# Output projection cut into nine pieces with a halved last tile, a 640/384 split of the final scaling, and restated slots for the weight splits

A Trainium2 kernel in raw Bass, reviewed for correctness before it was run.

## The reference

~~~python
import jax, jax.numpy as jnp
from jax import lax
import numpy as np
D_MODEL = 1024
BATCH = 1
SEQ = 512
DEPTH = 1
ATT_HEADS = 8
ATT_HEAD_DIM = 64
ATT_WIDTH = ATT_HEADS * ATT_HEAD_DIM
ROPE_FRACTION_DIV = 4
ATT_ROPE_DIM = ATT_HEAD_DIM // ROPE_FRACTION_DIV
ROPE_THETA = 500000.0
IDX_HEADS = 4
IDX_DIM = 64
IDX_ROPE_DIM = IDX_DIM // ROPE_FRACTION_DIV
TOPK_MAX = 256
Q_BLOCK = 128
RET_HEADS = 4
RET_QK_DIM = 64
RET_V_DIM = 128
RET_QK_WIDTH = RET_HEADS * RET_QK_DIM
RET_V_WIDTH = RET_HEADS * RET_V_DIM
RET_CHUNK = 128
RET_THETA = 10000.0
MIX_WIDTH = ATT_WIDTH + RET_V_WIDTH
SPLITS = (ATT_WIDTH, ATT_WIDTH, ATT_WIDTH, ATT_WIDTH,
          IDX_HEADS * IDX_DIM, IDX_DIM, IDX_HEADS,
          RET_QK_WIDTH, RET_QK_WIDTH, RET_V_WIDTH, RET_V_WIDTH)
IN_WIDTH = 4 * ATT_WIDTH + IDX_HEADS * IDX_DIM + IDX_DIM + IDX_HEADS + 2 * RET_QK_WIDTH + 2 * RET_V_WIDTH
EPS = 1e-6
kernel_name = "hymba_dsa_retention_gated_layer"
def rms_norm(x, g):
    xf = x.astype(jnp.float32)
    y = xf * lax.rsqrt(jnp.mean(xf * xf, axis=-1, keepdims=True) + EPS)
    return (y * g.astype(jnp.float32)).astype(x.dtype)
def rotary(x, pos, rot_dim, theta):
    half = rot_dim // 2
    inv = 1.0 / (theta ** (jnp.arange(half, dtype=jnp.float32) / half))
    ang = pos.astype(jnp.float32)[:, None] * inv[None, :]
    cos = jnp.cos(ang)[:, None, :]
    sin = jnp.sin(ang)[:, None, :]
    xr = x[..., :rot_dim].astype(jnp.float32)
    x1, x2 = xr[..., :half], xr[..., half:]
    rot = jnp.concatenate([x1 * cos - x2 * sin, x2 * cos + x1 * sin], axis=-1).astype(x.dtype)
    return jnp.concatenate([rot, x[..., rot_dim:]], axis=-1)
def dsa_attention(q, k, v, q_idx, k_idx, w_idx, topk):
    B, S, H, hd = q.shape
    n_blocks = S // Q_BLOCK
    s_pos = jnp.arange(S)
    k_idx_f = k_idx.astype(jnp.float32)
    def block(i):
        start = i * Q_BLOCK
        qb = lax.dynamic_slice_in_dim(q, start, Q_BLOCK, axis=1)
        qib = lax.dynamic_slice_in_dim(q_idx, start, Q_BLOCK, axis=1)
        wb = lax.dynamic_slice_in_dim(w_idx, start, Q_BLOCK, axis=1)
        t = start + jnp.arange(Q_BLOCK)
        logits = jnp.einsum('bqhd,bsd->bqhs', qib.astype(jnp.float32), k_idx_f) * (IDX_DIM ** -0.5)
        score = jnp.einsum('bqh,bqhs->bqs', wb.astype(jnp.float32) * (IDX_HEADS ** -0.5),
                           jax.nn.relu(logits))
        causal = s_pos[None, :] <= t[:, None]
        score = jnp.where(causal[None], score, -jnp.inf)
        _, sel = lax.top_k(score, topk)
        valid = sel <= t[None, :, None]
        kg = jax.vmap(lambda kb, ib: kb[ib])(k, sel)
        vg = jax.vmap(lambda vb, ib: vb[ib])(v, sel)
        att = jnp.einsum('bqhd,bqkhd->bhqk', qb.astype(jnp.float32),
                         kg.astype(jnp.float32)) * (hd ** -0.5)
        att = jnp.where(valid[:, None], att, -jnp.inf)
        p = jax.nn.softmax(att, axis=-1)
        out = jnp.einsum('bhqk,bqkhd->bqhd', p, vg.astype(jnp.float32))
        return out.astype(q.dtype)
    outs = lax.map(block, jnp.arange(n_blocks))
    return outs.transpose(1, 0, 2, 3, 4).reshape(B, S, H, hd)
def retention(q, k, v):
    B, S, H, dk = q.shape
    dv = v.shape[-1]
    C = RET_CHUNK
    N = S // C
    gamma = 1.0 - 2.0 ** (-5.0 - jnp.arange(H, dtype=jnp.float32))
    log_g = jnp.log(gamma)
    qf = q.astype(jnp.float32).reshape(B, N, C, H, dk)
    kf = (k.astype(jnp.float32) * (dk ** -0.5)).reshape(B, N, C, H, dk)
    vf = v.astype(jnp.float32).reshape(B, N, C, H, dv)
    idx = jnp.arange(C, dtype=jnp.float32)
    diff = idx[:, None] - idx[None, :]
    decay = jnp.where(diff[None] >= 0,
                      jnp.exp(log_g[:, None, None] * jnp.maximum(diff, 0.0)[None]), 0.0)
    scores = jnp.einsum('bnihd,bnjhd->bnhij', qf, kf) * decay[None, None]
    inner = jnp.einsum('bnhij,bnjhe->bnihe', scores, vf)
    zeta = jnp.exp(log_g[:, None] * (C - 1.0 - idx)[None, :])
    kv = jnp.einsum('bnjhd,hj,bnjhe->bnhde', kf, zeta, vf)
    g_chunk = jnp.exp(log_g * C)[None, :, None, None]
    def step(state, kv_n):
        return state * g_chunk + kv_n, state
    _, r_prev = lax.scan(step, jnp.zeros((B, H, dk, dv), jnp.float32), kv.transpose(1, 0, 2, 3, 4))
    r_prev = r_prev.transpose(1, 0, 2, 3, 4)
    xi = jnp.exp(log_g[:, None] * (idx + 1.0)[None, :])
    cross = jnp.einsum('bnihd,hi,bnhde->bnihe', qf, xi, r_prev)
    out = (inner + cross).reshape(B, S, H, dv)
    out = out * lax.rsqrt(jnp.mean(out * out, axis=-1, keepdims=True) + EPS)
    return out.astype(q.dtype)
def setup_inputs(seed: int = 0) -> dict:
    key = jax.random.key(seed)
    kx, kg, kin, kout, kf = jax.random.split(key, 5)
    x = jax.random.normal(kx, (BATCH, SEQ, D_MODEL), jnp.float32)
    norm_gain = 1.0 + 0.02 * jax.random.normal(kg, (DEPTH, D_MODEL), jnp.float32)
    w_in = jax.random.normal(kin, (DEPTH, D_MODEL, IN_WIDTH), jnp.float32) * (D_MODEL ** -0.5)
    w_out = jax.random.normal(kout, (DEPTH, MIX_WIDTH, D_MODEL), jnp.float32) * (MIX_WIDTH ** -0.5)
    final_gain = 1.0 + 0.02 * jax.random.normal(kf, (D_MODEL,), jnp.float32)
    return {"x": x, "norm_gain": norm_gain, "w_in": w_in, "w_out": w_out, "final_gain": final_gain}
def reference(x, norm_gain, w_in, w_out, final_gain):
    B, S, _ = x.shape
    pos = jnp.arange(S)
    topk = min(TOPK_MAX, S // 4)
    split_points = np.cumsum(SPLITS)[:-1].tolist()
    h = x
    for layer in range(DEPTH):
        u = rms_norm(h, norm_gain[layer])
        z = jnp.einsum('bsd,de->bse', u, w_in[layer])
        (q_a, k_a, v_a, g_a, q_i, k_i, w_i, q_r, k_r, v_r, g_r) = jnp.split(z, split_points, axis=-1)
        q_a = rotary(q_a.reshape(B, S, ATT_HEADS, ATT_HEAD_DIM), pos, ATT_ROPE_DIM, ROPE_THETA)
        k_a = rotary(k_a.reshape(B, S, ATT_HEADS, ATT_HEAD_DIM), pos, ATT_ROPE_DIM, ROPE_THETA)
        v_a = v_a.reshape(B, S, ATT_HEADS, ATT_HEAD_DIM)
        q_i = rotary(q_i.reshape(B, S, IDX_HEADS, IDX_DIM), pos, IDX_ROPE_DIM, ROPE_THETA)
        k_i = rotary(k_i.reshape(B, S, 1, IDX_DIM), pos, IDX_ROPE_DIM, ROPE_THETA)[:, :, 0, :]
        y_a = dsa_attention(q_a, k_a, v_a, q_i, k_i, w_i, topk).reshape(B, S, ATT_WIDTH)
        y_a = y_a * jax.nn.silu(g_a)
        q_r = rotary(q_r.reshape(B, S, RET_HEADS, RET_QK_DIM), pos, RET_QK_DIM, RET_THETA)
        k_r = rotary(k_r.reshape(B, S, RET_HEADS, RET_QK_DIM), pos, RET_QK_DIM, RET_THETA)
        v_r = v_r.reshape(B, S, RET_HEADS, RET_V_DIM)
        y_r = retention(q_r, k_r, v_r).reshape(B, S, RET_V_WIDTH)
        y_r = y_r * jax.nn.silu(g_r)
        mix = jnp.concatenate([y_a, y_r], axis=-1)
        h = h + jnp.einsum('bse,ed->bsd', mix, w_out[layer])
    return rms_norm(h, final_gain)
_drawn_inputs = setup_inputs
def setup_inputs(seed=0):
    import zlib
    import numpy as np
    out = dict(_drawn_inputs(seed))
    spreads = {}
    factors = {'norm_gain': 2.987, 'final_gain': 2.874}
    for name, (base, spread) in spreads.items():
        noise = np.random.default_rng([zlib.crc32(name.encode()), seed]).standard_normal(out[name].shape)
        drawn = base * np.exp(spread * noise) if base else spread * noise
        out[name] = __import__('jax').numpy.asarray(drawn.astype(out[name].dtype))
    for name, factor in factors.items():
        out[name] = (out[name] * factor).astype(out[name].dtype)
    return out
~~~

## The kernel before

This version passed the check below.

Parts that the change does not touch are left out, as marked.

~~~python
from contextlib import ExitStack
import numpy as np
import concourse.bass as bass
from concourse import mybir
F32 = mybir.dt.float32
F32R = mybir.dt.float32r
ALU = mybir.AluOpType
ACT = mybir.ActivationFunctionType
P = 128
SEQ, D_MODEL = 512, 1024
MT = SEQ // P
KT = D_MODEL // P
HEADS, HD = 8, 64
ATT_W = HEADS * HD
IDX_HEADS, IDX_DIM = 4, 64
ROPE_HALF = HD // 4 // 2
ROPE_THETA = 500000.0
TOPK = min(256, SEQ // 4)
RH, RQK, RV = 4, 64, 128
RET_THETA = 10000.0
RET_HALF = RQK // 2
EPS = 1e-6
MASKED = -1e30
TAKEN = -3e38
NEVER = -2e38
IDX_W = IDX_HEADS * IDX_DIM + IDX_DIM + IDX_HEADS
BASE = 4 * ATT_W
CHUNKS = [("idx", BASE, IDX_W), ("q", 0, ATT_W), ("k", ATT_W, ATT_W), ("v", 2 * ATT_W, ATT_W),
# ... lines 29 to 32 left out
NCH = len(CHUNKS)
CW = 512
OUT_CH = D_MODEL // CW
KH = KT // 2
KQ = 2
QS = KT // KQ
UNITS = QS * (NCH + OUT_CH)
RAW, RING = 3, 6
GROUPS = NCH * MT
OUT_GROUPS = OUT_CH * MT
C_V, C_RQK, C_RV, C_RG, C_AG = 3, 4, 5, 6, 7
ATT0 = MT * C_RQK
PAIRS = HEADS // 2
STEPS = MT * PAIRS
RET0 = MT * C_RG
TOPK0 = 5
ROUNDS = TOPK // 8
WARM_UP = 7
TAB = {}
# ... lines 52 to 57 left out
TAB_W = _at
def tables():
    t = np.zeros((P, TAB_W), np.float32)
    def put(name, a):
        lo, hi = TAB[name]
        t[:, lo:hi] = np.asarray(a, np.float32).reshape(P, hi - lo)
    def rope(half, theta):
        inv = np.float32(1.0) / (np.float32(theta) ** (np.arange(half, dtype=np.float32) / np.float32(half)))
        ang = (np.arange(SEQ, dtype=np.float32)[:, None] * inv[None, :]).astype(np.float32).astype(np.float64)
        c = np.cos(ang).reshape(MT, P, half).transpose(1, 0, 2)
        s = np.sin(ang).reshape(MT, P, half).transpose(1, 0, 2)
        return c, np.stack([-s, s], axis=2)
    c, s = rope(ROPE_HALF, ROPE_THETA)
    put("att_cos", c), put("att_sin", s)
# ... lines 72 to 82 left out
    put("causal", np.where(i[None, :] <= i[:, None], 0.0, MASKED))
    return t
def unit_source(u, w_in, w_out):
    c = u // QS
    if c < NCH:
        _, c0, w = CHUNKS[c]
        src = w_in[0]
    else:
        c0, w, src = CW * (c - NCH), CW, w_out[0]
    k0 = KQ * (u % QS)
    return src[k0 * P:(k0 + KQ) * P, c0:c0 + w].rearrange("(k p) c -> p k c", p=P), w
def splits_at(slot):
    u = QS * (slot // MT + 1)
    beside = {1: [u], 2: [u + 1], 3: [u + 2, u + 3]} if slot < MT else {0: [u], 1: [u + 1], 3: [u + 2, u + 3]}
    return [x for x in beside.get(slot % MT, []) if x < UNITS]
def steps_before_mix(m):
    return min(STEPS, GROUPS - 2 + m - ATT0)
def block_split_at(slot):
    if slot == ATT0 - 3:
        return 0
    s = slot + 1 - ATT0
    return s // PAIRS if 0 < s < STEPS and s % PAIRS == 0 else None
def rounds_at(slot):
    done = 0
    for g in range(TOPK0, slot + 1):
        n = min(4 if g <= 8 else 3 if g <= 12 else 2, ROUNDS * (MT - 1) - done)
        done += n
    return range(done - n, done) if slot >= TOPK0 else range(0)
def transposed(g):
    c = g // MT
    if g < 0 or g >= GROUPS or c not in (0, 1, 2, C_RQK):
        return None
    return g if c < 3 else g - MT
def hymba_layer(nc, x, norm_gain, w_in, w_out, final_gain, table, out):
    with ExitStack() as ctx:
        def sb(name, shape, dt=F32):
            return ctx.enter_context(nc.sbuf_tensor(name, shape, dt))
        def sem(name):
            return ctx.enter_context(nc.semaphore(name))
# ... lines 122 to 125 left out
        xT_lo = sb("xT_lo", [P, KT, SEQ], F32R)
        w_raw = sb("w_raw", [P, RAW, KQ * CW])
        w_hi = sb("w_hi", [P, RING, KQ * CW], F32R)
        w_lo = sb("w_lo", [P, RING, KQ * CW], F32R)
        with nc.sbuf_tensor("k_stack", [P, HEADS, SEQ], F32R) as k_stack:
            pass
        x_h = sb("x_h", [P, MT, D_MODEL])
        x_in, h_out = x_h, x_h
        qT = sb("qT", [P, PAIRS, SEQ])
        q_hl = sb("q_hl", [P, HEADS, P], F32R)
        q_lh = sb("q_lh", [P, HEADS, P], F32R)
        with nc.sbuf_tensor("idx_stack", [P, IDX_HEADS + 2, SEQ], F32R) as idx_stack:
# ... lines 138 to 142 left out
        kz = sb("kz", [P, MT, RH * RQK])
        zt = sb("zt", [P, 2, CW])
        w_idx = sb("w_idx", [P, MT, IDX_HEADS])
        keys = [None] + [sb(f"keys{b}", [P, (b + 1) * P]) for b in range(1, MT)]
# ... lines 147 to 150 left out
        mix = sb("mix", [P, MT, 2 * ATT_W])
        th = sb("th", [P, CW])
        tmp = sb("tmp", [P, CW])
        rope_a, rope_b = th, tmp
        junk = sb("junk", [P, CW])
        st_sb = sb("st_sb", [P, RH * P])
        state = zt[:, :, :].rearrange("p n (a e) -> p n a e", a=2)
        small = sb("small", [P, 128])
        gain_rows = st_sb[0:KT, 0:P]
        gain = small[:, 0:8]
        ssq, rstd, half_rstd = small[:, 8:12], small[:, 12:16], small[:, 16:20]
        row_max = small[:, 20:22]
        neg_max = small[:, 22:24]
        den = small[:, 24:40].rearrange("p (b h) -> p b h", b=2)
        rden, acoef = small[:, 40:48], small[:, 48:56]
        ret_ms, ret_r, rcoef = small[:, 56:60], small[:, 60:64], small[:, 64:68]
        out_ms, out_ms1, out_rstd = small[:, 68:76], small[:, 76:80], small[:, 80:84]
        minus_half, ms_eps = small[:, 84:88], small[:, 88:92]
        x_again = retT[:, 0:4, :]
        fgain = retT[:, 4:6, :].rearrange("p a c -> p (a c)")
        bank = [ctx.enter_context(nc.psum_tensor(f"bank{i}", [P, 512], F32)) for i in range(8)]
        proj_ps, score_ps, trans_ps, att_ps, mid_ps = bank[0:2], bank[2:4], bank[4:6], bank[6], bank[7]
        idx_ps = bank[2:6]
        warm_up_zero, x0_left, tab_in, x_loaded, gain_in = sem("warm_up_zero"), sem("x0_left"), sem("tab_in"), [sem(f"x_in{m}") for m in range(MT)], sem("gain_in")
        raw_in = [sem(f"raw_in{i}") for i in range(RAW)]
        again_in, fgain_in, stored = [sem(f"again_in{i}") for i in range(4)], sem("fgain_in"), sem("stored")
        ident_zero, ident_done = sem("ident_zero"), sem("ident_done")
        gain_t, gain_ok, xt_done, xhi_done, xlo_done = (sem(n) for n in ("gain_t", "gain_ok", "xt_done", "xhi_done", "xlo_done"))
        warmed, sq_even, sq_odd, minus_half_done, rstd_done, hrstd_done = (sem(n) for n in ("warmed", "sq_even", "sq_odd", "minus_half_done", "rstd_done", "hrstd_done"))
        whi_done, wlo_done, w_used, proj_done = sem("whi_done"), sem("wlo_done"), sem("w_used"), sem("proj_done")
        z_done, w_idx_done = sem("z_done"), sem("w_idx_done")
        rope_step, rope_done, t_done, t_evac, qx_done = (sem(n) for n in ("rope_step", "rope_done", "t_done", "t_evac", "qx_done"))
        idx_lo_done, idx_mm, relu_done, score_step, round_step, mask_done = (sem(n) for n in ("idx_lo_done", "idx_mm", "relu_done", "score_step", "round_step", "mask_done"))
        klo_done, q_hi_done, q_lo_done, qk_done, max_done, negmax_done, exp_done = (sem(n) for n in ("klo_done", "q_hi_done", "q_lo_done", "qk_done", "max_done", "negmax_done", "exp_done"))
        pt_done, pt_evac, pv_done, att_step, y_att_psum, att_mixed = (sem(n) for n in ("pt_done", "pt_evac", "pv_done", "att_step", "y_att_psum", "att_mixed"))
        tanh_done, rgate_done, agate_psum = (sem(n) for n in ("tanh_done", "rgate_done", "agate_psum"))
        state_zeroed, st_mm, st_evac, kv_mm, state_step, ret_mm, ret_sq, ret_step, y_ret_psum, ret_mixed = (
            sem(n) for n in ("state_zeroed", "st_mm", "st_evac", "kv_mm", "state_step", "ret_mm", "ret_sq", "ret_step", "y_ret_psum", "ret_mixed"))
        mixT_mm, mixhi_done, mixlo_done = sem("mixT_mm"), sem("mixhi_done"), sem("mixlo_done")
        h_added, h_gained, h_sq, h_step, left_ready, right_ready = (
            sem(n) for n in ("h_added", "h_gained", "h_sq", "h_step", "left_ready", "right_ready"))
        def T(name):
            lo, hi = TAB[name]
            return tab[:, lo:hi]
        def x_part(m):
            return KQ if m == 0 else KH
        def x_parts(m, k):
            return (0 if m == 0 else KT // KQ + 2 * (m - 1)) + k // x_part(m) + 1
        def x_ps(m, k):
            b = {0: 2, 1: 6, 2: 2, 3: 4}[m] + k // x_part(m)
            return bank[b][:, (k % x_part(m)) * P:(k % x_part(m) + 1) * P]
        block = ctx.enter_context(nc.Block())
        def cols(b):
            return (b + 1) * P
        @block.sync
        def _(sp):
            def load_x(m):
                sp.dma_start(x_in[:, m, :], x[0, m * P:(m + 1) * P, :]).then_inc(x_loaded[m], 16)
            sp.dma_start(gain_rows, norm_gain[0].rearrange("(k p) -> k p", p=P)).then_inc(gain_in, 16)
            sp.dma_start(x_in[:, 0, 0:CW], x[0, 0:P, 0:CW]).then_inc(x0_left, 16)
            sp.dma_start(x_in[:, 0, CW:], x[0, 0:P, CW:]).then_inc(x_loaded[0], 16)
            for u in range(UNITS):
                src, w = unit_source(u, w_in, w_out)
                if u >= RAW:
                    sp.wait_ge(wlo_done, u - RAW + 1)
                dst = w_raw[:, u % RAW, :].rearrange("p (k c) -> p k c", k=KQ)[:, :, 0:w]
                sp.dma_start(dst, src).then_inc(raw_in[u % RAW], 16)
                if u == 1:
                    load_x(1)
                if u == QS - 1:
                    load_x(2)
                    load_x(3)
                    sp.dma_start(tab[:, :], table).then_inc(tab_in, 16)
            sp.wait_ge(ret_mm, MT)
            sp.dma_start(x_again[:, 0, :], x[0, 0:P, 0:CW]).then_inc(again_in[0], 16)
            sp.dma_start(fgain, final_gain.rearrange("(a d) -> a d", a=1).broadcast_to([P, D_MODEL])).then_inc(fgain_in, 16)
            for i in range(1, OUT_GROUPS):
                n, m = i // MT, i % MT
                if i >= 4:
                    sp.wait_ge(h_gained, i - 3)
                    sp.wait_ge(h_sq, i - 3)
                sp.dma_start(x_again[:, i % 4, :], x[0, m * P:(m + 1) * P, n * CW:(n + 1) * CW]).then_inc(again_in[i % 4], 16)
            for m in range(MT):
                for n in range(2):
                    sp.wait_ge(right_ready if n else left_ready, m + 1)
                    sp.dma_start(out[0, m * P:(m + 1) * P, n * CW:(n + 1) * CW],
                                 h_out[:, m, n * CW:(n + 1) * CW]).then_inc(stored, 16)
            sp.wait_ge(stored, 16 * 2 * MT)
        @block.tensor
        def _(pe):
            pe.wait_ge(warm_up_zero, 1)
            for i in range(WARM_UP):
                pe.matmul(proj_ps[0][:, 0:P], th[:, 0:P], th[:, 0:P], start=True, stop=True)
            pe.wait_ge(ident_done, 1)
            pe.wait_ge(gain_in, 16)
            pe.transpose(mid_ps[:, 0:KT], gain_rows, ident[0:KT, 0:KT]).then_inc(gain_t, 1)
            def transpose_x(m):
                pe.wait_ge(x_loaded[m] if m else x0_left, 16)
                for k in range(KT):
                    if m == 0 and k == KH:
                        pe.wait_ge(x_loaded[0], 16)
                    if k == 0 and m == 1:
                        pe.wait_ge(gain_ok, 1)
                    if k == 0 and m >= 2:
                        pe.wait_ge(xlo_done, KT)
                    mm = pe.transpose(x_ps(m, k), x_in[:, m, k * P:(k + 1) * P], ident)
                    if k % x_part(m) == x_part(m) - 1:
                        mm.then_inc(xt_done, 1)
            transpose_x(0)
            def proj(g, q):
                c, m = g // MT, g % MT
                u, w = QS * c + q, CHUNKS[c][2] if c < NCH else CW
                if q == 0:
                    if 2 <= g < MT * C_RG + 2:
                        pe.wait_ge(z_done, g - 1)
                    elif MT * C_RG + 2 <= g < MT * C_AG + 2:
                        pe.wait_ge(rgate_done, g - 2 - MT * C_RG + 1)
                    elif MT * C_AG + 2 <= g < GROUPS + 2:
                        pe.wait_ge(agate_psum, g - 2 - MT * C_AG + 1)
                    elif g >= GROUPS + 2:
                        pe.wait_ge(h_added, g - 2 - GROUPS + 1)
                    if g >= GROUPS:
                        pe.wait_ge(mixlo_done, 2 * (m + 1))
                if g < MT:
                    pe.wait_ge(xlo_done, KT * g + KQ * (q + 1))
                pe.wait_ge(wlo_done, u + 1)
                o = proj_ps[g % 2][:, 0:w]
                hi = w_hi[:, u % RING, :].rearrange("p (k c) -> p k c", k=KQ)
                lo = w_lo[:, u % RING, :].rearrange("p (k c) -> p k c", k=KQ)
                for kk in range(KQ):
                    k = KQ * q + kk
                    xh, xl = (t[:, k, m * P:(m + 1) * P] for t in (xT_hi, xT_lo))
                    first, last = k == 0, k == KT - 1
                    pe.matmul(o, xh, hi[:, kk, 0:w], start=first, stop=False)
                    pe.matmul(o, xh, lo[:, kk, 0:w], start=False, stop=False)
                    mm = pe.matmul(o, xl, hi[:, kk, 0:w], start=False, stop=last)
                if q == QS - 1:
                    mm.then_inc(proj_done, 1)
                elif m == MT - 1:
                    mm.then_inc(w_used, 1)
            def transpose_group(g):
                i = transposed(g)
                if i is None:
                    return
                pe.wait_ge(rope_done, i + 1)
                if i == 0:
# ... lines 297 to 302 left out
                for j in range(3 if g < MT else 4):
                    mm = pe.transpose(mid_ps[:, j * P:(j + 1) * P], zt[:, g % 2, j * P:(j + 1) * P], ident)
                mm.then_inc(t_done, 1)
            def index_logits(b):
                pe.wait_ge(idx_lo_done, b + 1)
                for h in range(IDX_HEADS):
# ... lines 309 to 313 left out
                    q, o = idx_q[:, h, b * P:(b + 1) * P], idx_ps[h][:, 0:cols(b)]
                    pe.matmul(o, q, idx_kh[:, 0:cols(b)], start=True, stop=False)
                    pe.matmul(o, q, idx_kl[:, 0:cols(b)], start=False, stop=True).then_inc(idx_mm, 1)
            def values(s):
                b, p = s // PAIRS, s % PAIRS
                if p == 0 and b >= 1:
                    pe.wait_ge(y_att_psum, b)
                for hh in range(2):
                    h = 2 * p + hh
                    pe.wait_ge(pt_evac, 2 * s + hh + 1)
                    for j in range(b + 1):
                        mm = pe.matmul(att_ps[:, h * HD:(h + 1) * HD], probT[:, hh, j * P:(j + 1) * P],
                                       v_att[:, j, h * HD:(h + 1) * HD], start=(j == 0), stop=(j == b))
                mm.then_inc(pv_done, 1)
            def transpose_probs(s):
                b = s // PAIRS
                for hh in range(2):
# ... lines 331 to 336 left out
                    for j in range(b + 1):
                        mm = pe.transpose(trans_ps[hh][:, j * P:(j + 1) * P], prob[:, hh, j * P:(j + 1) * P], ident)
                    mm.then_inc(pt_done, 1)
            def scores(s):
                b, p = s // PAIRS, s % PAIRS
                pe.wait_ge(klo_done, MT)
                pe.wait_ge(q_lo_done, b + 1)
                for hh in range(2):
# ... lines 345 to 348 left out
                    h, o = 2 * p + hh, score_ps[hh][:, 0:cols(b)]
                    pe.matmul(o, q_hl[:, h, :], k_stack[:, h, 0:cols(b)], start=True, stop=False)
                    pe.matmul(o, q_lh[:, h, :], k_stack[:, h, 0:cols(b)], start=False, stop=True).then_inc(qk_done, 1)
            def ret_scores(n, hh):
                r = slice(64 * hh, 64 * hh + 64)
                if hh:
                    pe.wait_ge(st_mm, 2 * n + 1)
# ... lines 356 to 359 left out
                for h in (hh, hh + 2):
                    mm = pe.matmul(mid_ps[:, h * P:(h + 1) * P], krT[r, h // 2, n * P:(n + 1) * P],
                                   qrT[r, h // 2, n * P:(n + 1) * P], start=True, stop=True)
                mm.then_inc(st_mm, 1)
            def ret_kv(n):
                pe.wait_ge(st_evac, n + 1)
                for h in range(RH):
                    r = 64 * (h % 2)
                    mm = pe.matmul(mid_ps[r:r + 64, (h // 2) * RV:(h // 2 + 1) * RV],
                                   kz[:, n, h * RQK:(h + 1) * RQK], v_ret[:, n, h * RV:(h + 1) * RV],
                                   start=True, stop=True)
                mm.then_inc(kv_mm, 1)
            def ret_out(n):
                pe.wait_ge(st_evac, n + 1)
                pe.wait_ge(state_step, RH * min(n + 1, MT - 1))
                for p in range(2):
# ... lines 376 to 378 left out
                    for h in (2 * p, 2 * p + 1):
                        mm = pe.matmul(mid_ps[:, h * RV:(h + 1) * RV], st_sb[:, h * P:(h + 1) * P],
                                       v_ret[:, n, h * RV:(h + 1) * RV], start=(n == 0), stop=(n == 0 or h % 2 == 1))
                mm.then_inc(ret_mm, 1)
            def transpose_mix(m):
                pe.wait_ge(att_mixed, m + 1)
                pe.wait_ge(ret_mixed, m + 1)
                pe.wait_ge(pt_evac, 2 * steps_before_mix(m))
                for half in range(2):
                    if m >= 1:
                        pe.wait_ge(mixlo_done, 2 * (m - 1) + half + 1)
                    for j in range(KH):
                        e = (KH * half + j) * P
                        mm = pe.transpose(trans_ps[half][:, j * P:(j + 1) * P], mix[:, m, e:e + P], ident)
                    mm.then_inc(mixT_mm, 1)
            for g in range(GROUPS + OUT_GROUPS):
                proj(g, 0)
# ... lines 396 to 427 left out
        def _(act):
            def split_hi(u):
                w = unit_source(u, w_in, w_out)[1]
                act.wait_ge(raw_in[u % RAW], 16 * (u // RAW + 1))
                if u >= RING:
# ... lines 433 to 435 left out
                    else:
                        act.wait_ge(w_used, (QS - 1) * c + q + 1)
                s, d = (t.rearrange("p (k c) -> p k c", k=KQ)[:, :, 0:w] for t in (w_raw[:, u % RAW, :], w_hi[:, u % RING, :]))
                act.activation(d, s, ACT.Copy).then_inc(whi_done, 1)
# ... lines 440 to 450 left out
            act.wait_ge(ident_done, 1)
            act.activation(junk[:, 0:1], ident[:, 0:1], ACT.Exp).then_inc(warmed, 1)
            act.wait_ge(gain_ok, 1)
            for u in range(QS):
# ... lines 455 to 486 left out
            def transposed_out(g):
# ... lines 488 to 490 left out
                c, m = g // MT, g % MT
                t = slice(m * P, (m + 1) * P)
                act.wait_ge(t_done, i + 1)
                if c == 0:
# ... lines 495 to 497 left out
                    act.activation(idx_kh[:, t], mid_ps[:, 2 * P:3 * P], ACT.Copy).then_inc(t_evac, 1)
                    return
                if c == 2:
                    if i == 2 * MT:
# ... lines 502 to 506 left out
                    ins.then_inc(t_evac, 1)
                    return
                if i == 3 * MT:
                    act.wait_ge(idx_mm, IDX_HEADS * (MT - 1))
# ... lines 511 to 545 left out
            def ret_squares(n):
# ... lines 547 to 549 left out
                for h in range(RH):
                    if h == 0 and n:
                        act.wait_ge(ret_step, 3 * n)
                        act.wait_ge(ret_sq, RH * n)
                    act.activation(junk[:, h * RV:(h + 1) * RV], mid_ps[:, h * RV:(h + 1) * RV], ACT.Square, scale=RV ** -0.5,
                                   accum_out=ret_ms[:, h:h + 1]).then_inc(ret_sq, 1)
            def mix_hi(m):
                act.wait_ge(proj_done, GROUPS - MT + m + 1)
                for half in range(2):
                    act.wait_ge(mixT_mm, 2 * m + half + 1)
                    act.activation(xT_hi[:, KH * half:KH * (half + 1), m * P:(m + 1) * P],
                                   trans_ps[half][:, :].rearrange("p (k t) -> p k t", k=KH), ACT.Copy).then_inc(mixhi_done, 1)
            for g in range(GROUPS + OUT_GROUPS):
                for u in splits_at(g) if g >= MT else []:
                    split_hi(u)
                if 0 <= g - (GROUPS - 1) < MT:
                    mix_hi(g - (GROUPS - 1))
                transposed_out(g - 2)
                for u in splits_at(g) if g == MT - 1 else []:
                    split_hi(u)
                if g < GROUPS:
                    project_out(g)
                for u in splits_at(g) if g < MT - 1 else []:
                    split_hi(u)
                if g == 0:
                    x_hi(3)
                if MT <= g < 2 * MT - 1:
                    relus(g - MT + 1)
                if 0 <= g - ATT0 - 1 < STEPS:
                    probT_out(g - ATT0 - 1)
                if 0 <= g - ATT0 < STEPS:
                    exps(g - ATT0)
                if RET0 <= g < RET0 + 2 * MT and (g - RET0) % 2 == 1:
                    ret_squares((g - RET0) // 2)
                if block_split_at(g) is not None:
                    block_q_hi(block_split_at(g))
                if g >= GROUPS:
                    i = g - GROUPS
                    act.wait_ge(h_added, i + 1)
                    if i:
                        act.wait_ge(h_sq, i)
                    else:
                        act.wait_ge(ret_sq, RH * MT)
                    act.activation(junk[:, :], x_again[:, i % 4, :], ACT.Square,
                                   scale=D_MODEL ** -0.5, accum_out=out_ms[:, i:i + 1]).then_inc(h_sq, 1)
                    if i >= MT:
                        m = i - MT
                        right = h_out[:, m, CW:2 * CW]
                        act.wait_ge(h_gained, i + 1)
                        act.wait_ge(h_step, 2 * m + 2)
                        act.activation(right, right, ACT.Copy, scale=out_rstd[:, m:m + 1]).then_inc(right_ready, 1)
        @block.gpsimd
        def _(pool):
            step = 0
            def xi_times_q(m):
                t = slice(m * P, (m + 1) * P)
                pool.wait_ge(t_evac, 3 * MT + m + 1)
                pool.tensor_tensor(qxT[:, :, t], qrT[:, :, t], T("xi").rearrange("p (a t) -> p a t", a=2),
                                   ALU.mult).then_inc(qx_done, 1)
            def chain(ins):
                nonlocal step
                step += 1
                ins.then_inc(rope_step, 1)
                return step
            def rsqrt(out, ms, eps_at, done, count, more=None):
                n = ms.shape[1]
                if more is None:
                    pool.tensor_scalar(eps_at, ms, EPS, None, ALU.add).then_inc(done, 1)
                else:
                    pool.tensor_scalar(eps_at, ms, more, EPS, ALU.add, ALU.add).then_inc(done, 1)
                pool.wait_ge(done, count + 1)
                pool.tensor_tensor(out, eps_at, minus_half[:, 0:n], ALU.pow).then_inc(done, 1)
# ... lines 622 to 628 left out
            def x_rstd(m):
                pool.wait_ge(sq_odd if m % 2 else sq_even, m // 2 + 1)
                c = slice(m, m + 1)
                rsqrt(rstd[:, c], ssq[:, c], ms_eps[:, c], rstd_done, 2 * m)
                pool.tensor_scalar(half_rstd[:, c], rstd[:, c], 0.5, None, ALU.mult).then_inc(hrstd_done, 1)
            for g in range(GROUPS):
                i = transposed(g)
                if i is None:
# ... lines 637 to 655 left out
                for s in range(2):
                    chain(pool.tensor_tensor(ta[:, :, s, :], z[:, :, s, :], cos, ALU.mult))
                    last = chain(pool.tensor_tensor(tb[:, :, s, :], z[:, :, 1 - s, :],
                                                    sin[:, :, s, :].broadcast_to([P, heads, half]), ALU.mult))
                pool.wait_ge(rope_step, last)
                add = pool.tensor_tensor(z, ta, tb, ALU.add)
                if c in (1, 2):
                    add.then_inc(rope_done, 1)
                    continue
                last = chain(add)
                pool.wait_ge(rope_step, last)
                if c == 0:
                    pool.tensor_copy(zt[:, g % 2, 5 * HD:6 * HD], zt[:, g % 2, 4 * HD:5 * HD]).then_inc(rope_done, 1)
# ... lines 669 to 677 left out
            for n in range(MT):
                pool.wait_ge(ret_sq, RH * (n + 1))
                rsqrt(ret_r, ret_ms, ms_eps, ret_step, 3 * n)
                if n:
                    pool.wait_ge(y_ret_psum, n)
                pool.tensor_scalar(rcoef, ret_r, half_rstd[:, n:n + 1], None, ALU.mult).then_inc(ret_step, 1)
                pool.wait_ge(ret_step, 3 * n + 3)
            for m in range(MT):
                pool.wait_ge(h_sq, MT + m + 1)
                rsqrt(out_rstd[:, m:m + 1], out_ms[:, m:m + 1], out_ms1[:, m:m + 1], h_step, 2 * m,
                      out_ms[:, MT + m:MT + m + 1])
        @block.vector
        def _(dve):
            def split_lo(u):
                w = unit_source(u, w_in, w_out)[1]
                dve.wait_ge(whi_done, u + 1)
                s, h, d = (t.rearrange("p (k c) -> p k c", k=KQ)[:, :, 0:w]
                           for t in (w_raw[:, u % RAW, :], w_hi[:, u % RING, :].bitcast(F32), w_lo[:, u % RING, :]))
                dve.tensor_tensor(d, s, h, ALU.subtract).then_inc(wlo_done, 1)
            dve.memset(th[:, 0:P], 0.0).then_inc(warm_up_zero, 1)
# ... lines 698 to 700 left out
            def x_lo(m, ks=range(KT)):
                for k in ks:
                    dve.wait_ge(xhi_done, KT * m + x_part(m) * (k // x_part(m) + 1))
                    t = slice(m * P, (m + 1) * P)
                    dve.scalar_tensor_tensor(out=xT_lo[:, k, t], in0=x_ps(m, k), scalar=gain[:, k:k + 1],
                                             in1=xT_hi[:, k, t].bitcast(F32), op0=ALU.mult,
                                             op1=ALU.subtract).then_inc(xlo_done, 1)
            def square_x(m):
                dve.wait_ge(x_loaded[m], 16)
                dve.tensor_tensor_reduce(out=mix[:, m, :], in0=x_in[:, m, :], in1=x_in[:, m, :], scale=1.0 / D_MODEL,
                                         scalar=0.0, op0=ALU.mult, op1=ALU.add, accum_out=ssq[:, m:m + 1]).then_inc(sq_odd, 1)
            for u in range(QS):
                x_lo(0, range(KQ * u, KQ * (u + 1)))
                split_lo(u)
# ... lines 715 to 719 left out
            def index_lo(m):
                t = slice(m * P, (m + 1) * P)
                dve.wait_ge(t_evac, m + 1)
                for hh in range(2):
# ... lines 724 to 727 left out
            def key_lo(m):
                t = slice(m * P, (m + 1) * P)
                dve.wait_ge(t_evac, 2 * MT + m + 1)
                for hh in range(2):
# ... lines 732 to 742 left out
            def index_scores(b):
                dve.wait_ge(w_idx_done, b + 1)
                for h in range(IDX_HEADS):
# ... lines 746 to 749 left out
                    else:
                        dve.wait_ge(score_step, 5 * (b - 1) + h)
                        ins = dve.scalar_tensor_tensor(out=keys[b][:, :], in0=src, scalar=w, in1=keys[b][:, :],
                                                       op0=ALU.mult, op1=ALU.add)
                    ins.then_inc(score_step, 1)
                dve.wait_ge(score_step, 5 * (b - 1) + 4)
                diag = keys[b][:, b * P:(b + 1) * P]
                dve.tensor_tensor(diag, diag, T("causal"), ALU.add).then_inc(score_step, 1)
            def topk_round(r):
                b = 1 + r // ROUNDS
# ... lines 760 to 767 left out
            def masked_max(s):
# ... lines 769 to 773 left out
                for hh in range(2):
# ... lines 775 to 781 left out
                    dve.tensor_tensor_reduce(out=o, in0=score_ps[hh][:, 0:cols(b)], in1=mask, scale=1.0, scalar=TAKEN,
                                             op0=ALU.add, op1=ALU.max, accum_out=row_max[:, hh:hh + 1]).then_inc(max_done, 1)
                dve.wait_ge(max_done, 2 * s + 2)
                dve.tensor_scalar(neg_max, row_max, -(HD ** -0.5), None, ALU.mult).then_inc(negmax_done, 1)
            tmp_read = [None]
            def gate(g):
# ... lines 788 to 794 left out
                dst = mix[:, m, w] if straight else tmp[:, :]
                dve.scalar_tensor_tensor(out=dst, in0=th[:, :], scalar=1.0, in1=proj_ps[g % 2][:, :], op0=ALU.add,
                                         op1=ALU.mult).then_inc(rgate_done if ret else agate_psum, 1)
                if not straight:
# ... lines 799 to 828 left out
            def next_state(n):
# ... lines 830 to 836 left out
                for h in range(RH):
                    p, hh = h // 2, h % 2
                    r, w = slice(64 * hh, 64 * hh + 64), slice(hh * RV, (hh + 1) * RV)
                    kv = mid_ps[r, p * RV:(p + 1) * RV]
                    if n == 0:
                        ins = dve.tensor_copy(state[r, 0, p, w], kv)
                    else:
                        ins = dve.scalar_tensor_tensor(out=state[r, n % 2, p, w], in0=state[r, (n - 1) % 2, p, w],
                                                       scalar=T("g_chunk")[r, p:p + 1], in1=kv,
                                                       op0=ALU.mult, op1=ALU.add)
                    ins.then_inc(state_step, 1)
            def retention_out(n):
# ... lines 849 to 858 left out
                dve.tensor_tensor(half, half, tmp[:, :], ALU.mult).then_inc(ret_mixed, 1)
                tmp_read[0] = (ret_mixed, n + 1)
            def mix_lo(m):
                for half in range(2):
                    dve.wait_ge(mixhi_done, 2 * m + half + 1)
                    ks, t = slice(KH * half, KH * (half + 1)), slice(m * P, (m + 1) * P)
                    dve.tensor_tensor(xT_lo[:, ks, t], trans_ps[half][:, :].rearrange("p (k t) -> p k t", k=KH),
                                      xT_hi[:, ks, t].bitcast(F32), ALU.subtract).then_inc(mixlo_done, 1)
            def add_residual(i):
                n, m = i // MT, i % MT
                w = slice(n * CW, (n + 1) * CW)
                h = x_again[:, i % 4, :]
                dve.wait_ge(proj_done, GROUPS + i + 1)
                dve.wait_ge(again_in[i % 4], 16 * (i // 4 + 1))
                dve.tensor_tensor(h, proj_ps[i % 2][:, :], h, ALU.add).then_inc(h_added, 1)
                dve.wait_ge(h_added, i + 1)
                dve.wait_ge(fgain_in, 16)
                if i == 0:
                    dve.wait_ge(qk_done, 2 * STEPS)
                dve.tensor_tensor(h_out[:, m, w], h, fgain[:, w], ALU.mult).then_inc(h_gained, 1)
            def normalise(m):
                dve.wait_ge(h_step, 2 * m + 2)
                w = slice(0, CW)
                dve.tensor_scalar(h_out[:, m, w], h_out[:, m, w], out_rstd[:, m:m + 1], None, ALU.mult).then_inc(left_ready, 1)
            for g in range(GROUPS + OUT_GROUPS):
                for u in splits_at(g) if g >= MT else []:
                    split_lo(u)
                if 0 <= g - 2 < MT:
                    index_lo(g - 2)
                if 0 <= g - 2 - 2 * MT < MT:
                    key_lo(g - 2 - 2 * MT)
                for u in splits_at(g - (g == MT - 2)) if g in (MT - 2, MT - 1) else []:
                    split_lo(u)
                if g >= RET0 + 1 and (g - RET0) % 2 == 1 and (g - RET0) // 2 < MT - 1:
                    next_state((g - RET0) // 2)
                if 0 <= g - (GROUPS - 1) < MT:
                    mix_lo(g - (GROUPS - 1))
                if MT * C_RG <= g < GROUPS:
                    gate(g)
                if g >= GROUPS:
                    add_residual(g - GROUPS)
                    if g >= GROUPS + MT:
                        normalise(g - GROUPS - MT)
                if MT <= g < 2 * MT - 1:
                    index_scores(g - MT + 1)
                s = g - ATT0 - 2
                if 0 <= s < STEPS and s % PAIRS == PAIRS - 1:
                    attention_out(s // PAIRS)
                if RET0 <= g < RET0 + 2 * MT and (g - RET0) % 2 == 0:
                    decayed((g - RET0) // 2)
                if 0 <= g - ATT0 < STEPS:
                    masked_max(g - ATT0)
                if RET0 <= g < RET0 + 2 * MT and (g - RET0) % 2 == 1:
                    retention_out((g - RET0) // 2)
                if block_split_at(g) is not None:
                    block_q_lo(block_split_at(g))
                for u in splits_at(g) if g == MT - 2 else []:
                    split_lo(u)
                for r in rounds_at(g):
                    topk_round(r)
    return nc
_INS = ["x", "norm_gain", "w_in", "w_out", "final_gain"]
def kernel(**inputs):
    import concourse.bacc as bacc
    from concourse.bass_utils import run_bass_kernel_spmd
    nc = bacc.Bacc("TRN2", target_bir_lowering=False, num_devices=1)
    arrays = {n: np.ascontiguousarray(inputs[n]) for n in _INS}
    arrays["table"] = tables()
    args = [nc.dram_tensor(f"in_{n}", a.shape, mybir.dt.from_np(a.dtype), kind="ExternalInput").ap()
            for n, a in arrays.items()]
    out = nc.dram_tensor("out", (1, SEQ, D_MODEL), F32, kind="ExternalOutput").ap()
    hymba_layer(nc, *args, out)
    r = run_bass_kernel_spmd(nc, [{f"in_{n}": a for n, a in arrays.items()}], core_ids=[0])
    return r.results[0]["out"]
~~~

## The change

The tail after the last matmul is shortened. The last 512-column output tile of row block 3 becomes two 256-column pieces, so the residual add, gain and square of the first half overlap the matmuls of the second. GpSimd adds the two earlier partial mean squares of that block while it waits for the third. The final scaling gives the Vector engine columns 0 to 639 and the Scalar engine the remaining 384, and one function with a place argument now states where each weight split stands on both engines.

~~~diff
--- before.py
+++ after.py
@@ -38,9 +38,12 @@
 QS = KT // KQ
 UNITS = QS * (NCH + OUT_CH)
 RAW, RING = 3, 6
 GROUPS = NCH * MT
-OUT_GROUPS = OUT_CH * MT
+OUT_PIECES = [(m, n * CW, CW) for n in range(OUT_CH) for m in range(MT)]
+OUT_PIECES[-1:] = [(MT - 1, D_MODEL - CW + w, CW // 2) for w in (0, CW // 2)]
+OUT_GROUPS = len(OUT_PIECES)
+LEFT = 5 * P
 C_V, C_RQK, C_RV, C_RG, C_AG = 3, 4, 5, 6, 7
 ATT0 = MT * C_RQK
 PAIRS = HEADS // 2
 STEPS = MT * PAIRS
@@ -90,12 +93,15 @@
     else:
         c0, w, src = CW * (c - NCH), CW, w_out[0]
     k0 = KQ * (u % QS)
     return src[k0 * P:(k0 + KQ) * P, c0:c0 + w].rearrange("(k p) c -> p k c", p=P), w
-def splits_at(slot):
+def splits_at(slot, place):
     u = QS * (slot // MT + 1)
-    beside = {1: [u], 2: [u + 1], 3: [u + 2, u + 3]} if slot < MT else {0: [u], 1: [u + 1], 3: [u + 2, u + 3]}
-    return [x for x in beside.get(slot % MT, []) if x < UNITS]
+    if slot < MT:
+        units = {(2, "middle"): [u], (2, "end"): [u + 1], (3, "middle"): [u + 2, u + 3]}
+    else:
+        units = {(0, "start"): [u], (1, "start"): [u + 1], (3, "start"): [u + 2, u + 3]}
+    return [x for x in units.get((slot % MT, place), []) if x < UNITS]
 def steps_before_mix(m):
     return min(STEPS, GROUPS - 2 + m - ATT0)
 def block_split_at(slot):
     if slot == ATT0 - 3:
@@ -163,9 +169,9 @@
         neg_max = small[:, 22:24]
         den = small[:, 24:40].rearrange("p (b h) -> p b h", b=2)
         rden, acoef = small[:, 40:48], small[:, 48:56]
         ret_ms, ret_r, rcoef = small[:, 56:60], small[:, 60:64], small[:, 64:68]
-        out_ms, out_ms1, out_rstd = small[:, 68:76], small[:, 76:80], small[:, 80:84]
+        out_ms, out_ms1, out_rstd = small[:, 92:92 + OUT_GROUPS], small[:, 76:80], small[:, 80:84]
         minus_half, ms_eps = small[:, 84:88], small[:, 88:92]
         x_again = retT[:, 0:4, :]
         fgain = retT[:, 4:6, :].rearrange("p a c -> p (a c)")
         bank = [ctx.enter_context(nc.psum_tensor(f"bank{i}", [P, 512], F32)) for i in range(8)]
@@ -186,10 +192,10 @@
         tanh_done, rgate_done, agate_psum = (sem(n) for n in ("tanh_done", "rgate_done", "agate_psum"))
         state_zeroed, st_mm, st_evac, kv_mm, state_step, ret_mm, ret_sq, ret_step, y_ret_psum, ret_mixed = (
             sem(n) for n in ("state_zeroed", "st_mm", "st_evac", "kv_mm", "state_step", "ret_mm", "ret_sq", "ret_step", "y_ret_psum", "ret_mixed"))
         mixT_mm, mixhi_done, mixlo_done = sem("mixT_mm"), sem("mixhi_done"), sem("mixlo_done")
-        h_added, h_gained, h_sq, h_step, left_ready, right_ready = (
-            sem(n) for n in ("h_added", "h_gained", "h_sq", "h_step", "left_ready", "right_ready"))
+        h_part, h_added, h_gained, h_sq, h_step, left_ready, right_ready = (
+            sem(n) for n in ("h_part", "h_added", "h_gained", "h_sq", "h_step", "left_ready", "right_ready"))
         def T(name):
             lo, hi = TAB[name]
             return tab[:, lo:hi]
         def x_part(m):
@@ -223,19 +229,18 @@
                     sp.dma_start(tab[:, :], table).then_inc(tab_in, 16)
             sp.wait_ge(ret_mm, MT)
             sp.dma_start(x_again[:, 0, :], x[0, 0:P, 0:CW]).then_inc(again_in[0], 16)
             sp.dma_start(fgain, final_gain.rearrange("(a d) -> a d", a=1).broadcast_to([P, D_MODEL])).then_inc(fgain_in, 16)
-            for i in range(1, OUT_GROUPS):
+            for i in range(1, OUT_CH * MT):
                 n, m = i // MT, i % MT
                 if i >= 4:
                     sp.wait_ge(h_gained, i - 3)
                     sp.wait_ge(h_sq, i - 3)
                 sp.dma_start(x_again[:, i % 4, :], x[0, m * P:(m + 1) * P, n * CW:(n + 1) * CW]).then_inc(again_in[i % 4], 16)
             for m in range(MT):
-                for n in range(2):
-                    sp.wait_ge(right_ready if n else left_ready, m + 1)
-                    sp.dma_start(out[0, m * P:(m + 1) * P, n * CW:(n + 1) * CW],
-                                 h_out[:, m, n * CW:(n + 1) * CW]).then_inc(stored, 16)
+                for ready, w in ((left_ready, slice(0, LEFT)), (right_ready, slice(LEFT, D_MODEL))):
+                    sp.wait_ge(ready, m + 1)
+                    sp.dma_start(out[0, m * P:(m + 1) * P, w], h_out[:, m, w]).then_inc(stored, 16)
             sp.wait_ge(stored, 16 * 2 * MT)
         @block.tensor
         def _(pe):
             pe.wait_ge(warm_up_zero, 1)
@@ -257,10 +262,14 @@
                     if k % x_part(m) == x_part(m) - 1:
                         mm.then_inc(xt_done, 1)
             transpose_x(0)
             def proj(g, q):
-                c, m = g // MT, g % MT
-                u, w = QS * c + q, CHUNKS[c][2] if c < NCH else CW
+                if g < GROUPS:
+                    c, m, c0, w = g // MT, g % MT, 0, CHUNKS[g // MT][2]
+                else:
+                    m, c0, w = OUT_PIECES[g - GROUPS]
+                    c, c0 = NCH + c0 // CW, c0 % CW
+                u = QS * c + q
                 if q == 0:
                     if 2 <= g < MT * C_RG + 2:
                         pe.wait_ge(z_done, g - 1)
                     elif MT * C_RG + 2 <= g < MT * C_AG + 2:
@@ -280,11 +289,11 @@
                 for kk in range(KQ):
                     k = KQ * q + kk
                     xh, xl = (t[:, k, m * P:(m + 1) * P] for t in (xT_hi, xT_lo))
                     first, last = k == 0, k == KT - 1
-                    pe.matmul(o, xh, hi[:, kk, 0:w], start=first, stop=False)
-                    pe.matmul(o, xh, lo[:, kk, 0:w], start=False, stop=False)
-                    mm = pe.matmul(o, xl, hi[:, kk, 0:w], start=False, stop=last)
+                    pe.matmul(o, xh, hi[:, kk, c0:c0 + w], start=first, stop=False)
+                    pe.matmul(o, xh, lo[:, kk, c0:c0 + w], start=False, stop=False)
+                    mm = pe.matmul(o, xl, hi[:, kk, c0:c0 + w], start=False, stop=last)
                 if q == QS - 1:
                     mm.then_inc(proj_done, 1)
                 elif m == MT - 1:
                     mm.then_inc(w_used, 1)
@@ -559,18 +568,18 @@
                     act.wait_ge(mixT_mm, 2 * m + half + 1)
                     act.activation(xT_hi[:, KH * half:KH * (half + 1), m * P:(m + 1) * P],
                                    trans_ps[half][:, :].rearrange("p (k t) -> p k t", k=KH), ACT.Copy).then_inc(mixhi_done, 1)
             for g in range(GROUPS + OUT_GROUPS):
-                for u in splits_at(g) if g >= MT else []:
+                for u in splits_at(g, "start"):
                     split_hi(u)
                 if 0 <= g - (GROUPS - 1) < MT:
                     mix_hi(g - (GROUPS - 1))
                 transposed_out(g - 2)
-                for u in splits_at(g) if g == MT - 1 else []:
+                for u in splits_at(g, "middle"):
                     split_hi(u)
                 if g < GROUPS:
                     project_out(g)
-                for u in splits_at(g) if g < MT - 1 else []:
+                for u in splits_at(g, "end"):
                     split_hi(u)
                 if g == 0:
                     x_hi(3)
                 if MT <= g < 2 * MT - 1:
@@ -589,13 +598,15 @@
                     if i:
                         act.wait_ge(h_sq, i)
                     else:
                         act.wait_ge(ret_sq, RH * MT)
-                    act.activation(junk[:, :], x_again[:, i % 4, :], ACT.Square,
+                    m, c0, w = OUT_PIECES[i]
+                    complete = c0 + w == D_MODEL
+                    tile, c0 = c0 // CW * MT + m, c0 % CW
+                    act.activation(junk[:, 0:w], x_again[:, tile % 4, c0:c0 + w], ACT.Square,
                                    scale=D_MODEL ** -0.5, accum_out=out_ms[:, i:i + 1]).then_inc(h_sq, 1)
-                    if i >= MT:
-                        m = i - MT
-                        right = h_out[:, m, CW:2 * CW]
+                    if complete:
+                        right = h_out[:, m, LEFT:D_MODEL]
                         act.wait_ge(h_gained, i + 1)
                         act.wait_ge(h_step, 2 * m + 2)
                         act.activation(right, right, ACT.Copy, scale=out_rstd[:, m:m + 1]).then_inc(right_ready, 1)
         @block.gpsimd
@@ -683,10 +694,16 @@
                 pool.tensor_scalar(rcoef, ret_r, half_rstd[:, n:n + 1], None, ALU.mult).then_inc(ret_step, 1)
                 pool.wait_ge(ret_step, 3 * n + 3)
             for m in range(MT):
                 pool.wait_ge(h_sq, MT + m + 1)
-                rsqrt(out_rstd[:, m:m + 1], out_ms[:, m:m + 1], out_ms1[:, m:m + 1], h_step, 2 * m,
-                      out_ms[:, MT + m:MT + m + 1])
+                first, last = m, out_ms[:, MT + m:MT + m + 1]
+                if m == MT - 1:
+                    pool.tensor_tensor(last, last, out_ms[:, m:m + 1], ALU.add).then_inc(h_part, 1)
+                    pool.wait_ge(h_part, 1)
+                    first = OUT_GROUPS - 1
+                    pool.wait_ge(h_sq, OUT_GROUPS)
+                rsqrt(out_rstd[:, m:m + 1], out_ms[:, first:first + 1], out_ms1[:, m:m + 1], h_step, 2 * m,
+                      last)
         @block.vector
         def _(dve):
             def split_lo(u):
                 w = unit_source(u, w_in, w_out)[1]
@@ -864,31 +881,32 @@
                     ks, t = slice(KH * half, KH * (half + 1)), slice(m * P, (m + 1) * P)
                     dve.tensor_tensor(xT_lo[:, ks, t], trans_ps[half][:, :].rearrange("p (k t) -> p k t", k=KH),
                                       xT_hi[:, ks, t].bitcast(F32), ALU.subtract).then_inc(mixlo_done, 1)
             def add_residual(i):
-                n, m = i // MT, i % MT
-                w = slice(n * CW, (n + 1) * CW)
-                h = x_again[:, i % 4, :]
+                m, c0, width = OUT_PIECES[i]
+                w, tile, c0 = slice(c0, c0 + width), c0 // CW * MT + m, c0 % CW
+                h = x_again[:, tile % 4, c0:c0 + width]
                 dve.wait_ge(proj_done, GROUPS + i + 1)
-                dve.wait_ge(again_in[i % 4], 16 * (i // 4 + 1))
-                dve.tensor_tensor(h, proj_ps[i % 2][:, :], h, ALU.add).then_inc(h_added, 1)
+                dve.wait_ge(again_in[tile % 4], 16 * (tile // 4 + 1))
+                dve.tensor_tensor(h, proj_ps[i % 2][:, 0:width], h, ALU.add).then_inc(h_added, 1)
                 dve.wait_ge(h_added, i + 1)
                 dve.wait_ge(fgain_in, 16)
                 if i == 0:
                     dve.wait_ge(qk_done, 2 * STEPS)
                 dve.tensor_tensor(h_out[:, m, w], h, fgain[:, w], ALU.mult).then_inc(h_gained, 1)
-            def normalise(m):
+            def normalise(m, i):
+                dve.wait_ge(h_gained, i + 1)
                 dve.wait_ge(h_step, 2 * m + 2)
-                w = slice(0, CW)
+                w = slice(0, LEFT)
                 dve.tensor_scalar(h_out[:, m, w], h_out[:, m, w], out_rstd[:, m:m + 1], None, ALU.mult).then_inc(left_ready, 1)
             for g in range(GROUPS + OUT_GROUPS):
-                for u in splits_at(g) if g >= MT else []:
+                for u in splits_at(g, "start"):
                     split_lo(u)
                 if 0 <= g - 2 < MT:
                     index_lo(g - 2)
                 if 0 <= g - 2 - 2 * MT < MT:
                     key_lo(g - 2 - 2 * MT)
-                for u in splits_at(g - (g == MT - 2)) if g in (MT - 2, MT - 1) else []:
+                for u in splits_at(g, "middle"):
                     split_lo(u)
                 if g >= RET0 + 1 and (g - RET0) % 2 == 1 and (g - RET0) // 2 < MT - 1:
                     next_state((g - RET0) // 2)
                 if 0 <= g - (GROUPS - 1) < MT:
@@ -896,10 +914,11 @@
                 if MT * C_RG <= g < GROUPS:
                     gate(g)
                 if g >= GROUPS:
                     add_residual(g - GROUPS)
-                    if g >= GROUPS + MT:
-                        normalise(g - GROUPS - MT)
+                    m, c0, w = OUT_PIECES[g - GROUPS]
+                    if c0 + w == D_MODEL:
+                        normalise(m, g - GROUPS)
                 if MT <= g < 2 * MT - 1:
                     index_scores(g - MT + 1)
                 s = g - ATT0 - 2
                 if 0 <= s < STEPS and s % PAIRS == PAIRS - 1:
@@ -911,9 +930,9 @@
                 if RET0 <= g < RET0 + 2 * MT and (g - RET0) % 2 == 1:
                     retention_out((g - RET0) // 2)
                 if block_split_at(g) is not None:
                     block_q_lo(block_split_at(g))
-                for u in splits_at(g) if g == MT - 2 else []:
+                for u in splits_at(g, "end"):
                     split_lo(u)
                 for r in rounds_at(g):
                     topk_round(r)
     return nc
~~~

## The check

The check is the build for the chip, then a run in the instruction-level simulator with its race detector on. The run must end, and the outputs must be finite and agree with the reference within bounds. The ways it can end:

A. it passes
B. a data race: two accesses to the same memory (SBUF, PSUM or DRAM) that nothing orders, a PSUM bank conflict among them
C. a semaphore race: a wait that different increments can meet, or an increment or clear that is not ordered with a wait and can change what the wait sees
D. deadlock or hang: instructions wait on each other for ever, whether the build finds the cycle, the simulator stops, or the run times out
E. NaN or inf turns up in an output or on the way
F. wrong values: finite, but they differ from the reference by more than the check allows
G. a read of memory that was never written or still holds another tile's data, or an access out of bounds
H. the build refuses the kernel: no space, an operand or instruction that the hardware rules do not allow, or a check of the builder such as low-precision accumulation
I. the chip stops the program with an error

## The review, before the run

**Piece list.** `OUT_PIECES` has nine entries. Pieces 0–3 are the left tiles, pieces 4–6 are (0..2, 512, 512), piece 7 is (3, 512, 256) and piece 8 is (3, 768, 256). The test `c0 + w == D_MODEL` holds for 4, 5, 6 and 8, which is once per row block. `left_ready` and `right_ready` therefore each reach 4. SP issues eight stores, matching `16 * 2 * MT`.

**PE and PSUM.**
- Pieces 7 and 8 both resolve to c = 9, so they read units 36–39 with c0 = 0 and 256. These are the last units, in ring slots 0–3, and nothing overwrites them.
- Piece 7 uses bank 1 and piece 8 bank 0. At g = 40, PE waits for `h_added` ≥ 7, so piece 6 has left bank 0. DVE reads `proj_ps[i % 2][:, 0:width]`, and 32 + i has the same parity as i.
- `start` at k = 0 covers exactly the 256 columns that are read later.
- `w_used` gets three extra increments from g = 40. The last wait that concerns it is for unit 39 replacing unit 33, which needs 26. Those increments finish in group 35, so the extras meet no wait.

**x_again.** SP still loads eight tiles (`range(1, OUT_CH * MT)` after tile 0). Pieces 7 and 8 both map to tile 7, slot 3, and wait for `again_in[3]` ≥ 32. Tile 7 is loaded after `h_gained` ≥ 4 and `h_sq` ≥ 4, when piece 3 is finished. The two pieces use columns 0:256 and 256:512, so the DVE add of piece 8 does not touch what ACT squares for piece 7.

**Mean square.** `out_ms` moves to `small[:, 92:101]`, which is inside 128 columns and past `ms_eps` at 88:92. For m = 3, Pool waits for `h_sq` ≥ 8 and adds column 3 into column 7. It then waits for `h_part` and for `h_sq` ≥ 9, and calls `rsqrt` with column 8 plus column 7. That sums pieces 3, 7 and 8, each scaled by 1/1024 through `scale=D_MODEL ** -0.5`. ACT writes column 8 while Pool writes column 7, so the bytes are disjoint. `h_step` goes from 6 to 8, and both consumers wait for 8.

**Final scaling.** DVE now scales 0:640, which includes columns it has just written. The new `dve.wait_ge(h_gained, i + 1)` covers that same-engine read after write. For m = 3 the wait is 9, which covers both right-hand pieces. ACT scales 640:1024 after the same count. The two ranges and the two stores meet at `LEFT` and do not overlap.

**junk.** Each square after that of piece 0 waits for `h_sq` ≥ i before overwriting it, piece 8 included.

**Weight splits.** DVE keeps its order: unit 4 in the middle of slot 2, 5 at its end, 6 and 7 in the middle of slot 3. ACT's `split_hi(4)` moves from the end of slot 1 to the middle of slot 2, after `transposed_out(0)`. Two points rule out a cycle:
- The transpose of group 0 needs only units 0–3, and unit 4 is first needed by group 4. DVE reaches `split_lo(4)` only after `index_lo(0)`, which needs the `t_evac` that ACT gives just before.
- SP loads unit 4 after `wlo_done` ≥ 2, and unit 7 after 5. Units stay in order on both engines, so the meaning of the `whi_done` and `wlo_done` counts holds.

From slot 4 on, the schedule is unchanged. At g = 36–40 the unit numbers are at least 40 and are filtered out.

**Extra trip g = 40.** `rounds_at` is exhausted at 48 rounds, `transposed` returns None, `block_split_at` returns None, and the visible guarded stages are out of range.

**Numerics.** Only the summation order of 512 squares changes.

**Least trust.** The PE slot loop is partly not shown and now runs one more trip. The three-way sum for m = 3 comes next, since it has the only new semaphore. The counts in the sum close, and nothing visible suggests an unguarded stage in the loop.

Chances: A 93%, B 2%, C 1%, D 1%, E 0.5%, F 1%, G 0.5%, H 1%, I 0%.

Forecast: A.

## The result

The version passed the check.

## Why

The pass settles that the run ended, that the race detector found nothing and that the values agreed. It does not say which line kept each place safe; the counts below do that. The altered versions described below ("had", "with the old", "without") were not run.

**Piece index against tile index.** There are nine pieces but still eight loaded tiles. SP loads with `range(1, OUT_CH * MT)`, and both DVE and ACT turn columns back into a tile with `c0 // CW * MT + m`. Pieces 7 and 8 both give tile 7, so both use slot 3, and DVE waits for `again_in[3]` to reach 32. Had DVE kept the piece index, piece 8 would have waited for `again_in[0]` to reach 48. Only tiles 0 and 4 raise that semaphore, to 32, so the wait would never end. Had ACT kept it, it would have squared slot 0.

**Weights and PSUM.** At g = 40, `c = NCH + c0 // CW` gives 9, so PE reads units 36 to 39, and `hi[:, kk, c0:c0 + w]` takes columns 256 to 511 of them. With the old `0:w`, piece 8 would have repeated the columns of piece 7; the last 256 outputs of row block 3 would be wrong, and the mean square that scales the whole block with them. Piece 8 writes bank 0, last used by piece 6. PE waits there for `h_added` ≥ 7, which is the add of piece 6.

**The wider left part.** Formerly DVE scaled columns 0 to 511, which piece m had written four pieces earlier. Those writes were ordered by a chain: SP loads tile m + 4 only after `h_gained` ≥ m + 1, and piece m + 4 waits for that load. Columns 512 to 639 are now written by the piece just finished for blocks 0 to 2, and by piece 7 for block 3. For blocks 0 to 2 the wait on `h_step` does not cover them, because `h_sq` follows `h_added` and not `h_gained`. The new `dve.wait_ge(h_gained, i + 1)` is what orders them there; for block 3, where the add and gain of piece 8 stand in between, it counts to 9 and so takes in the gain of piece 7. Without it the scaling in blocks 0 to 2 would be a same-engine read after write with no semaphore. The Trainium skill ("VectorE: DVE Perf Modes") says the engine's drain between instructions does not make such a read safe.

**The three-way mean square.** For m = 3, Pool waits for `h_sq` ≥ 8, adds column 3 into column 7, then waits for `h_part` and for `h_sq` ≥ 9 before `rsqrt` reads columns 7 and 8. Those are pieces 3, 7 and 8, which cover 512 + 256 + 256 = 1024 columns, each scaled by 1/1024. Without the wait for 9, nothing would order the read of column 8 after ACT's write.

**Extra increments.** `w_used` rises three more times at g = 40. The last `w_used` wait is for the reuse of unit 33's ring slot and needs 26, which group 35 already supplies.

**Weight splits.** DVE's order is the same as before: 4, 5, then 6 and 7. ACT moves unit 4 behind `transposed_out(0)`. Group 0 needs units 0 to 3 only, so no wait that is printed points back to unit 4.

**Not settled.** The body of the PE slot loop is partly left out. That its extra trip does no harm rests on the run having passed, not on lines that can be read. Nothing shows whether the tail became shorter.

## On a chip

The pass gives no timing on a chip, so the gain in the tail is open. The Trainium skill ("SBUF — State Buffer") says a `tensor_scalar` within SBUF can take a two-port mode that, if it starts first, blocks GpSimd for the whole instruction, so the wider 640-column scaling may delay Pool's next `rsqrt`; this is a matter of time, not of ordering. How closely the chip's float32r products and GpSimd `pow` match the simulator's values rests on nothing shown.

## The review in hindsight

The forecast was right. The deciding step was treating the piece number and the tile number as two different counters: the review found that "Pieces 7 and 8 both map to tile 7, slot 3, and wait for `again_in[3]` ≥ 32", and followed the same pair through bank parity, weight columns and the `out_ms` columns.

It also found what the new `dve.wait_ge(h_gained, i + 1)` is for. It did not say why the earlier version could do without that wait, namely that SP's load of tile m + 4 already followed `h_gained` ≥ m + 1. That would have shown that the wait is essential once `LEFT` passes 512, and not merely cautious.

The place it trusted least, the partly omitted PE loop with one more trip, was a fair choice, and the pass closes it only in effect. No real error was found in its counts.

## What to carry to other kernels

When one tile of a loop is split into pieces, list every use of the old index and decide for each whether it now means the piece or the tile: load slots, semaphore targets, bank parity, weight columns and accumulator columns. Moving the border between two engines' shares can bring freshly written columns under an instruction whose old waits covered only older ones, so ask again which semaphore the writer of those columns raises. Extra increments on a shared semaphore can let a wait pass too early; find every wait on it that they could help to meet, and the number that the last one needs.
